# A change to a kernel

A Trainium2 kernel in Tile for eight cores. Each change is traced through the code before it is run; then its result is given, and at the end why.

## The inputs

From the reference program:

~~~python
D_MODEL = 2048
BATCH = 1
SEQ = 128
DEPTH = 2
DEC_BATCH = 1
DEC_SEQ = 256
PAST_LEN = 128
GRID_W = 64
EXPAND = 2
E_MIX = EXPAND * D_MODEL
E_A = E_MIX // 2
E_B = E_MIX - E_A
HEAD_DIM = 128
N_HEADS_A = E_A // HEAD_DIM
NA_ROWS = 8
NA_COLS = 16
NA_QB = 16
NA_KS = NA_QB + NA_COLS
SHORT_CONV = 3
E_C = E_MIX
CONF_CONV = 31
N_EVEN = (DEPTH + 1) // 2
N_ODD = DEPTH // 2
ALPHA = (2.0 * DEPTH) ** 0.25
BETA = (8.0 * DEPTH) ** -0.25
LN_EPS = 1e-5
NEG_BIG = -1e30
kernel_name = "hybrid_natten_shortconv_conformer_dit_step"
_drawn_inputs = setup_float32
def setup_float32(seed: int = 0) -> dict:
    key = jax.random.key(0)
    ks = jax.random.split(key, 24)
    f32 = jnp.float32
    nrm = lambda k, s: jax.random.normal(k, s, f32)
    return {
        "x_prompt": nrm(ks[0], (BATCH, SEQ, D_MODEL)),
        "x_sample": nrm(ks[1], (DEC_BATCH, DEC_SEQ, D_MODEL)),
        "cache_k": nrm(ks[2], (DEC_BATCH, N_EVEN, PAST_LEN, N_HEADS_A, HEAD_DIM)),
        "cache_v": nrm(ks[3], (DEC_BATCH, N_EVEN, PAST_LEN, N_HEADS_A, HEAD_DIM)),
        "c": nrm(ks[4], (DEC_BATCH, D_MODEL)),
        "c_ctx": nrm(ks[5], (D_MODEL,)),
        "w_ada": nrm(ks[6], (DEPTH, D_MODEL, 3 * D_MODEL)) * D_MODEL ** -0.5,
        "b_ada": nrm(ks[7], (DEPTH, 3 * D_MODEL)) * 0.01,
        "ln_g": 1.0 + 0.01 * nrm(ks[8], (DEPTH, D_MODEL)),
        "ln_b": 0.01 * nrm(ks[9], (DEPTH, D_MODEL)),
        "w_in_even": nrm(ks[10], (N_EVEN, D_MODEL, 4 * E_A + 4 * E_B)) * D_MODEL ** -0.5,
        "conv_short_w": nrm(ks[11], (N_EVEN, SHORT_CONV, E_B)) * SHORT_CONV ** -0.5,
        "rpb": 0.02 * nrm(ks[12], (N_EVEN, N_HEADS_A, 2 * NA_ROWS - 1, 2 * NA_COLS - 1)),
        "w_out_even": nrm(ks[13], (N_EVEN, E_MIX, D_MODEL)) * (E_MIX ** -0.5) * BETA,
        "w_in_odd": nrm(ks[14], (N_ODD, D_MODEL, 3 * E_C)) * D_MODEL ** -0.5,
        "conv_conf_w": nrm(ks[15], (N_ODD, CONF_CONV, E_C)) * CONF_CONV ** -0.5,
        "conv_conf_b": 0.01 * nrm(ks[16], (N_ODD, E_C)),
        "ln_conf_g": 1.0 + 0.01 * nrm(ks[17], (N_ODD, E_C)),
        "ln_conf_b": 0.01 * nrm(ks[18], (N_ODD, E_C)),
        "w_out_odd": nrm(ks[19], (N_ODD, E_C, D_MODEL)) * (E_C ** -0.5) * BETA,
    }
def setup_float32(seed=0):
    import zlib
    import numpy as np
    out = dict(_drawn_inputs(seed))
    spreads = {}
    factors = {'cache_k': 4.48,
     'cache_v': 4.059,
     'b_ada': 5.251,
     'ln_g': 12.908,
     'ln_b': 12.911,
     'rpb': 200.0,
     'conv_conf_b': 23.292,
     'ln_conf_g': 200.0,
     'ln_conf_b': 200.0}
    for name, (base, spread) in spreads.items():
        noise = np.random.default_rng([zlib.crc32(name.encode()), seed]).standard_normal(out[name].shape)
        drawn = base * np.exp(spread * noise) if base else spread * noise
        out[name] = __import__('jax').numpy.asarray(drawn.astype(out[name].dtype))
    for name, factor in factors.items():
        out[name] = (out[name] * factor).astype(out[name].dtype)
    return out
def setup_inputs():
    return {k: jnp.asarray(v).astype(jnp.bfloat16) for k, v in setup_float32(0).items()}
~~~

## The kernel

This version passes the check below. Parts that the changes do not touch are left out, as marked.

~~~python
import numpy as np
import concourse.bass as bass
from concourse import mybir
BF = mybir.dt.bfloat16
F32 = mybir.dt.float32
ALU = mybir.AluOpType
ACT = mybir.ActivationFunctionType
AX = mybir.AxisListType
GROUPS = [list(range(8))]
CORES = ("core_a", "core_b", "hbm")
ALPHA = 4.0 ** 0.25
EPS = 1e-5
NEG = -1e30
def input_shard_spec():
    return {
        "cache_k": (None, None, None, CORES, None),
        "cache_v": (None, None, None, CORES, None),
        "rpb": (None, CORES, None, None),
        "conv_short_w": (None, None, CORES),
        "conv_conf_w": (None, None, CORES),
        "conv_conf_b": (None, CORES),
# ... lines 22 to 25 left out
def _const_bf():
    ident = np.eye(128, dtype=np.float32)
    sel = np.zeros((128, 2, 32), np.float32)
# ... lines 29 to 32 left out
    rev = np.zeros((128, 2, 128), np.float32)
    for l in range(2):
        for j in range(64):
            rev[j, l, l * 64 + 63 - j] = 1.0
    mask = np.zeros((128, 64), np.float32)
    for j in range(64):
        cq = 63 - j
        s = min(max(cq - 8, 0), 48)
# ... lines 41 to 47 stand in the diff
        for f in range(4):
            chan[4 * c + f, c] = 1.0
            back[4 * c + 3 - f, f, c] = 1.0
    return np.concatenate(
        [ident, sel.reshape(128, 64), rev.reshape(128, 256), mask, chan, back.reshape(128, 128), ones], axis=1
    )
def _const_f32():
    avg = np.zeros((128, 128), np.float32)
    for a in range(128):
        for b in range(128):
            if a % 16 == b % 16:
                avg[a, b] = 1.0 / 2048
    return np.concatenate([avg, np.eye(128, dtype=np.float32)], axis=1)
def kernel(tc, ins, outs):
# ... lines 62 to 64 left out
    cb_d = nc.inline_tensor(_const_bf().astype(ml_dtypes.bfloat16), name="consts_bf")
    cf_d = nc.inline_tensor(_const_f32(), name="consts_f32")
    with ExitStack() as es:
        wp = es.enter_context(tc.tile_pool(name="w", bufs=6))
        w2 = es.enter_context(tc.tile_pool(name="w2", bufs=4))
        sb = es.enter_context(tc.tile_pool(name="sb", bufs=1))
        tp = es.enter_context(tc.tile_pool(name="tp", bufs=2))
        dr = es.enter_context(tc.tile_pool(name="dr", bufs=1, space=bass.MemoryType.DRAM))
        pm = es.enter_context(tc.tile_pool(name="pm", bufs=4, space=bass.MemoryType.PSUM))
        pa = es.enter_context(tc.tile_pool(name="pa", bufs=2, space=bass.MemoryType.PSUM))
        pt = es.enter_context(tc.tile_pool(name="pt", bufs=2, space=bass.MemoryType.PSUM))
# ... lines 76 to 79 left out
        def psum_aux():
            return pa.tile([128, 512], F32, name="aux", tag="aux")
        def psum_tr():
            return pt.tile([128, 1024], BF, name="tr", tag="tr")
        class Group:
# ... lines 85 to 91 left out
            def send(self, src, slot=None, repeat=None, rearrange=None, sizes=None):
                dst, r = slot or self.reserve()
                n = self.cc.remote_dma_broadcast_einops(
                    dst, src, remote_sem=r, repeat=repeat, rearrange=rearrange, sizes=sizes
# ... lines 96 to 101 left out
        def dap(src, pattern, off=0):
            return bass.AP(src.tensor, src.offset + off, pattern)
        x_in = {"S": ins["x_sample"], "P": ins["x_prompt"]}
        TT = {"S": 256, "P": 128}
        CH = (("S", 0), ("S", 1), ("P", 0))
        crow = sb.tile([32, 128], BF, name="crow")
        nc.scalar.dma_start(out=crow[0:16, :], in_=ins["c"][:, :].rearrange("o (k p) -> (o k) p", p=128))
        nc.scalar.dma_start(out=crow[16:32, :], in_=ins["c_ctx"][:].rearrange("(k p) -> k p", p=128))
        cb = sb.tile([128, 673], BF, name="cb")
        nc.scalar.dma_start(out=cb[:, 0:128], in_=cb_d[:, 0:128])
        ident = cb[:, 0:128]
        sel = cb[:, 128:192].rearrange("p (i c) -> p i c", i=2)
        rev = cb[:, 192:448].rearrange("p (i c) -> p i c", i=2)
# ... lines 115 to 121 stand in the diff
            nc.sync.dma_start(
                out=t[:, 8 * h : 8 * h + 8, :],
                in_=src2d[h * 1024 : h * 1024 + 1024, bass.ds(start, 256)].rearrange("(k p) c -> p k c", p=128),
            )
        def load_cols(t, src2d, start):
            nc.sync.dma_start(
                out=t[:], in_=src2d[:, bass.ds(start, 256)].rearrange("(k p) c -> p k c", p=128)
            )
        def wtile():
            return wp.tile([128, 16, 256], BF, name="w", tag="w")
# ... lines 132 to 134 left out
        w_ada = ins["w_ada"]
        we = ins["w_in_even"][0]
        ada = {}
        ada[0, 0] = w2tile()
        load_cols(ada[0, 0], w_ada[0], pid * 256)
        xcol = {}
        for st, mt in (("P", 1), ("S", 2)):
            t = sb.tile([128, mt, 256], BF, name=f"xcol{st}")
            nc.sync.dma_start(out=t[:], in_=x_in[st][0, :, own].rearrange("(m p) c -> p m c", p=128))
            xcol[st] = t
        brow = sb.tile([12, 128], BF, name="brow")
        bview = ins["b_ada"][:, :].rearrange("l (q r) -> (l q) r", q=3)
        nc.sync.dma_start(out=brow[:], in_=bview[:, own].rearrange("a (j c) -> j a c", j=2))
        ada[0, 1] = w2tile()
        load_half(ada[0, 1], w_ada[0], pid * 256 + 2048, 0)
        load_half(ada[0, 1], w_ada[0], pid * 256 + 2048, 1)
        wseg = {"q": wtile(), "k": wtile()}
        load_cols(wseg["q"], we, pid * 256)
        mhalf = sb.tile([128, 4], F32, name="mhalf")
        nc.gpsimd.memset(mhalf[:], -0.5)
# ... lines 155 to 160 stand in the diff
        )
        for n, k in enumerate(("conv_conf_b", "ln_conf_g", "ln_conf_b")):
# ... lines 163 to 174 stand in the diff
            nc.gpsimd.tensor_copy(sel4[:, :, f, :, f], ident.rearrange("p (i c) -> p i c", i=4))
        wpad = sb.tile([128, 4, 40], BF, name="wpad")
        nc.gpsimd.memset(wpad[:], 0.0)
        ups = {}
        for st in ("S", "P"):
            ups[st] = sb.tile([128, 2, TT[st] + 2], BF, name=f"up{st}")
            for e in (0, TT[st] + 1):
                nc.gpsimd.memset(ups[st][:, :, e : e + 1], 0.0)
        tps = psum_tr()
        nc.tensor.transpose(tps[:, 0:32], crow[:], ident[0:32, 0:32])
        cT = sb.tile([128, 32], F32, name="cT")
        nc.vector.tensor_copy(cT[:], tps[:, 0:32])
        cth = sb.tile([128, 32], F32, name="cth")
        nc.scalar.activation(cth[:], cT[:], ACT.Tanh, scale=0.5)
        cs2 = sb.tile([128, 32], F32, name="cs2")
        nc.vector.scalar_tensor_tensor(cs2[:], cth[:], 1.0, cT[:], ALU.add, ALU.mult)
        sc = sb.tile([128, 16, 2], BF, name="sc")
        nc.vector.tensor_scalar(
# ... lines 193 to 196 left out
            ALU.mult,
        )
        def ada_mm(l, q, ps, col, halves=(0, 1), js=(0, 1)):
# ... lines 200 to 209 left out
        def ada_out(l, q, ps, col, name, plus=0.0):
            t = sb.tile([128, 2, 2], F32, name=name)
            nc.vector.scalar_tensor_tensor(
                t[:],
                ps[:, col : col + 4].rearrange("p (j s) -> p j s", j=2),
                plus,
                bT[:, :, 3 * l + q : 3 * l + q + 1].broadcast_to([128, 2, 2]),
                ALU.add,
                ALU.add,
            )
            return t
        psA = psum_aux()
        ada_mm(0, 0, psA, 0)
        tps = psum_tr()
        nc.tensor.transpose(tps[:, 0:12], brow[:], ident[0:12, 0:12])
        bT = sb.tile([128, 2, 6], F32, name="bT")
# ... lines 226 to 233 stand in the diff
                        xT[st][:, (j * mt + m) * 128 : (j * mt + m) * 128 + 128],
# ... lines 235 to 240 stand in the diff
        hT = {}
        hloc = {}
        for st, ci in (("P", 1), ("S", 0)):
            T = TT[st]
            loc = sb.tile([128, 2, T], BF, name=f"hloc{st}")
            hloc[st] = loc
            for j in range(2):
                if st == "P":
                    nc.vector.tensor_scalar(
                        loc[:, j, :],
                        xT[st][:, j * T : j * T + T],
                        scale0[:, j, ci : ci + 1],
                        shift0[:, j, ci : ci + 1],
                        ALU.mult,
                        ALU.add,
                    )
                else:
                    nc.scalar.activation(
                        loc[:, j, :],
                        xT[st][:, j * T : j * T + T],
                        ACT.Identity,
# ... lines 262 to 288 stand in the diff
        for st in ("P", "S"):
# ... lines 290 to 304 stand in the diff
                out=xres[:, n, :],
                in_=x_in[st][0, bass.ds(pid * 16 + m * 128, 16), :].rearrange("p (b c) -> b p c", b=8),
            )
        gb_t = sb.tile([128, 4, 256], BF, name="gb_t")
        for n, k in enumerate(("ln_g", "ln_b")):
            for l in range(2):
                src = ins[k][l, :]
# ... lines 312 to 353 stand in the diff
            pT = sb.tile([128, 22], F32, name="pT")
            nc.vector.tensor_copy(pT[:], tps[:, 0:22])
            pT2 = sb.tile([128, 8], F32, name="pT2")
            nc.vector.tensor_scalar(pT2[:], tps[:, 14:22], 0.5, None, ALU.mult)
            for h in range(2):
                nc.vector.tensor_tensor(
                    rpbT[:, h, :, :],
                    rpbT[:, h, :, :],
                    maskc[0:64, :].unsqueeze(1).broadcast_to([64, 7, 64]),
                    ALU.add,
                )
            tps = psum_tr()
            for h in range(2):
# ... lines 367 to 373 stand in the diff
        def proj(st, w, hk, mid=None):
            T = TT[st]
            ps = psum_mm()
            for j in range(2):
                for kt in range(16):
                    nc.tensor.matmul(
                        ps[:, j * T : j * T + T],
                        w[:, kt, j * 128 : j * 128 + 128],
                        hk(st, kt),
                        start=kt == 0,
                        stop=kt == 15,
                    )
                if j == 0 and mid:
                    mid()
            return ps[:, 0 : 2 * T].rearrange("p (j t) -> p j t", j=2)
        def act(st, name, dt=BF, shape=None, tag=None):
            T = TT[st]
            return sb.tile(shape or [128, 2, T], dt, name=f"{name}{st}", tag=f"{tag or name}{st}")
        E = {"S": {}, "P": {}}
        def do_q(st):
            ps = proj(st, wseg["q"], h0)
            E[st]["q"] = act(st, "q")
            nc.scalar.activation(E[st]["q"][:], ps, ACT.Copy, scale=128.0**-0.5)
        def do_k(st):
            ps = proj(st, wseg["k"], h0)
            E[st]["k"] = act(st, "k")
            nc.vector.tensor_copy(E[st]["k"][:], ps)
        def do_v(st):
            mt = TT[st] // 128
# ... lines 403 to 421 left out
            nc.vector.scalar_tensor_tensor(E[st]["ga"][:], th[:], 1.0, ps, ALU.add, ALU.mult)
# ... lines 423 to 427 left out
        def do_xin(st, mid=None):
# ... lines 429 to 431 left out
            nc.vector.tensor_tensor(up[:, :, 1 : T + 1], ps, E[st]["cg"][:], ALU.mult)
# ... lines 433 to 450 left out
        def do_gb(st, mid=None):
            E[st]["gbp"] = proj(st, wseg["gb"], h0, mid)
        def do_gbe(st):
# ... lines 454 to 458 left out
            nc.vector.scalar_tensor_tensor(sg[:], th[:], 1.0, ps, ALU.add, ALU.mult)
            nc.vector.scalar_tensor_tensor(cv[:], sg[:], 0.5, cv[:], ALU.mult, ALU.mult)
        def do_bg(st):
            ps = proj(st, wseg["bg"], h0)
            nc.vector.tensor_tensor(E[st]["o"][:, 2:4, :], ps, E[st]["cv"][:], ALU.mult)
        A = {}
        def att_scores(st, h):
            nk = 3 if st == "S" else 1
            K = nk * 128
            e = E[st]
            for m in range(TT[st] // 128):
                ps = psum_aux()
                qm = e["q"][:, h, m * 128 : m * 128 + 128]
                if st == "S":
                    for l in range(2):
                        rq = 2 * m + l
                        nc.tensor.matmul(
                            ps[:, 0:256],
                            rev[0:64, l, :],
                            rpbT[:, h, 3 - rq : 7 - rq, :].rearrange("p a b -> p (a b)"),
                            start=l == 0,
                            stop=False,
                        )
                    nc.tensor.matmul(ps[:, 0:256], qm, e["k"][:, h, :], start=False, stop=True)
                    nc.tensor.matmul(ps[:, 256:384], qm, kcT[:, h, :], start=True, stop=True)
                else:
                    nc.tensor.matmul(ps[:, 0:128], qm, e["k"][:, h, :], start=True, stop=True)
                mx = tp.tile([128, 1], F32, name="mx")
                nc.vector.tensor_reduce(mx[:], ps[:, 0:K], axis=AX.X, op=ALU.max, negate=True)
# ... lines 488 to 493 stand in the diff
                nc.vector.tensor_scalar(pn[:, 0:K], pe[:, 0:K], rc[:], None, ALU.mult)
                A[st, h, m] = pn
        def att_trans(st, h):
            nk = 3 if st == "S" else 1
            K = nk * 128
            pT_ = act(st, f"pT{h}", shape=[128, nk, TT[st]])
            A[st, h] = pT_
            for m in range(TT[st] // 128):
                tps = psum_tr()
                for b in range(nk):
                    nc.tensor.transpose(
                        tps[:, b * 128 : b * 128 + 128], A[st, h, m][:, b * 128 : b * 128 + 128], ident
                    )
                nc.vector.tensor_copy(
                    pT_[:, :, m * 128 : m * 128 + 128],
                    tps[:, 0:K].rearrange("p (b q) -> p b q", b=nk),
                )
        def att_pv(st, h):
            T = TT[st]
            nk = 3 if st == "S" else 1
            e = E[st]
            po = psum_aux()
            for b in range(nk):
                if b < T // 128:
                    vv = e["v"][:, b, h * 128 : h * 128 + 128]
                else:
                    vv = vc[:, h * 128 : h * 128 + 128]
                nc.tensor.matmul(po[:, 0:T], vv, A[st, h][:, b, :], start=b == 0, stop=b == nk - 1)
            nc.vector.scalar_tensor_tensor(
                e["o"][:, h, :], po[:, 0:T], 0.5, e["ga"][:, h, :], ALU.mult, ALU.mult
# ... lines 524 to 527 left out
        def out_proj(o, tok, wo, group, mid=None):
            part = tp.tile([128, 2048], BF, name="part")
# ... lines 530 to 548 left out
        def ln_sum(recv, gate, res):
# ... lines 550 to 562 left out
            nc.vector.tensor_tensor(z[:], ps[:, 0:256], gate, ALU.mult)
            nc.vector.scalar_tensor_tensor(
                z[:], res, ALPHA, z[:], ALU.mult, ALU.add, accum_out=s[:, 0:1]
# ... lines 566 to 569 left out
        def ln_stat(z, s):
            pst = psum_aux()
            nc.tensor.matmul(pst[:, 0:2], avg, s[:], start=True, stop=True)
            t = tp.tile([128, 4], F32, name="t")
            nc.vector.tensor_tensor(t[:, 0:2], pst[:, 0:2], epsr[:], ALU.add)
            nc.vector.scalar_tensor_tensor(
                t[:, 2:3], t[:, 0:1], t[:, 0:1], t[:, 1:2], ALU.mult, ALU.subtract, reverse1=True
            )
            nc.gpsimd.tensor_tensor(t[:, 3:4], t[:, 2:3], mhalf[:, 0:1], ALU.pow)
            return t
        def ln_apply(out, z, t, g, b):
            tmp = tp.tile([128, 256], F32, name="tmp")
# ... lines 582 to 595 stand in the diff
            def vv(q):
                return va[:, :, q, :].rearrange("p s j -> p j s")
            nc.vector.tensor_copy(vv(0), gate0[:])
            nc.vector.tensor_tensor(vv(1), sc1[:], g0, ALU.mult)
            nc.vector.tensor_tensor(sc1[:], sc1[:], b0, ALU.mult)
            nc.vector.tensor_tensor(vv(2), sc1[:], sh1[:], ALU.add)
            nc.vector.tensor_copy(vv(3), gate1[:])
            vb = sb.tile([128, 16], BF, name="vb")
            nc.vector.tensor_copy(vb[:], va[:].rearrange("p s q j -> p (s q j)"))
            return vb
        def vec_gather(vb):
            tps = psum_tr()
            nc.tensor.transpose(tps[0:16, 0:128], vb[:], ident)
            vrow = sb.tile([16, 128], BF, name="vrow")
            nc.vector.tensor_copy(vrow[:], tps[0:16, 0:128])
# ... lines 611 to 615 left out
            for n, st in enumerate(("S", "P")):
                for q, name in enumerate(("gate0", "A", "B", "gate1")):
# ... lines 618 to 622 left out
        def b_mod(n, z, t):
            st, m = CH[n]
            hbs[n] = tp.tile([128, 256], BF, name="hb")
            ln_apply(hbs[n][:], z, t, vec["A", st], vec["B", st])
        def b_send(n):
            st, m = CH[n]
            hb = hbs[n]
            tps = psum_tr()
            for i in range(2):
                nc.tensor.transpose(
                    tps[:, i * 128 : i * 128 + 128], hb[:, i * 128 : i * 128 + 128], ident
                )
            loc = tp.tile([128, 256], BF, name="hl1")
            nc.scalar.activation(loc[:], tps[:, 0:256], ACT.Copy)
# ... lines 637 to 639 left out
        def h1(st, kt):
            b, hf = kt // 2, kt % 2
            lo = hf * 128 + b * 16
            return hT1[st][:, :, :, lo : lo + 16]
        wct = {}
        cw_left = [(ct, i) for ct in range(4) for i in range(4)]
        def cw(n, eng=nc.vector):
            for _ in range(min(n, len(cw_left))):
                conv_weights(*cw_left.pop(0), eng)
        def conv_weights(ct, i, eng):
            if i == 0:
                t = w2.tile([128, 4608], BF, name="w2", tag="w2")
                wct[ct] = t[:].rearrange("p (i d c g) -> p i d c g", i=4, d=9, c=32)
            eng.tensor_tensor(
                wct[ct][:, i],
                wexp[:, 4 * ct + i, :].rearrange("p (d g) -> p d g", d=9).unsqueeze(2).broadcast_to([128, 9, 32, 4]),
# ... lines 656 to 667 stand in the diff
        do_v("S")
        tps = psum_tr()
        for h in range(2):
            nc.tensor.transpose(tps[:, h * 128 : h * 128 + 128], E["P"]["k"][:, h, :], ident)
        kv = sb.tile([128, 2, 256], BF, name="kv")
        nc.vector.tensor_copy(kv[:, 0, :], tps[:, 0:256])
# ... lines 674 to 696 stand in the diff
        wo_e = []
        for half in range(2):
            t = wtile()
            nc.sync.dma_start(
                out=t[:].rearrange("p a b -> p (a b)").rearrange("p (k c) -> p k c", k=2),
                in_=ins["w_out_even"][0, bass.ds(pid * 256 + half * 2048, 256), :].rearrange(
# ... lines 703 to 705 left out
            wo_e.append(t)
        wo_even = wo_view(wo_e)
        nc.sync.dma_start(
            out=vt[:].rearrange("p s q c -> p (s q c)"), in_=dap(src, [[2048, 8], [0, 16], [1, 2048]])
# ... lines 710 to 716 left out
        hT1["S"] = sb.tile([128, 2, 8, 256], BF, name="h1S", tag="hTS")
        ga = Group([rcv[0][:], rcv[1][:], hT1["S"][:, 0], hT1["S"][:, 1], rcv[2][:]])
        grp["bS"] = ga
        r0 = out_proj(E["S"]["o"], 0, wo_even, ga)
        for h in range(2):
            att_pv("P", h)
        cw(1)
        r1 = out_proj(E["S"]["o"], 128, wo_even, ga)
        zs0 = ln_sum(r0, vec["gate0", "S"], xres[:, 0, :])
        do_cg("P")
        t0 = ln_stat(*zs0)
        b_mod(0, zs0[0], t0)
        zs1 = ln_sum(r1, vec["gate0", "S"], xres[:, 1, :])
        do_xin("P", lambda: b_send(0))
        t1 = ln_stat(*zs1)
        b_mod(1, zs1[0], t1)
# ... lines 733 to 735 left out
        b_keep(0, zs0[0], t0)
        do_bg("P")
        b_keep(1, zs1[0], t1)
        r2 = out_proj(E["P"]["o"], 0, wo_even, ga)
        cw(2)
        wod = ins["w_in_odd"][0]
# ... lines 742 to 747 stand in the diff
        for half in range(2):
            t = wtile()
            nc.sync.dma_start(
                out=t[:].rearrange("p a b -> p (a b)").rearrange("p (k c) -> p k c", k=2),
                in_=ins["w_out_odd"][0, half * 256 : half * 256 + 256, :].rearrange(
# ... lines 753 to 755 left out
            wo_o.append(t)
# ... lines 757 to 759 left out
        uc = sb.tile([128, 4, 384], BF, name="uc", tag="pT1S")
        sq = sb.tile([128, 4, 384], BF, name="sq", tag="sgS")
# ... lines 762 to 764 left out
        def odd_a(st, half, mid=None):
            return proj(st, wod_t[f"a{half}"], h1, mid)
        def odd_b(st, half, psa, mid=None):
            psb = proj(st, wod_t[f"b{half}"], h1, mid)
            th = act(st, "th", F32)
            nc.scalar.activation(th[:], psb, ACT.Tanh, scale=0.5)
            nc.vector.scalar_tensor_tensor(
                u[:, 2 * half : 2 * half + 2, OFF[st] : OFF[st] + TT[st]], th[:], 1.0, psa, ALU.add, ALU.mult
# ... lines 773 to 780 stand in the diff
            nc.vector.scalar_tensor_tensor(
                g[:, 2 * half : 2 * half + 2, OFF[st] : OFF[st] + TT[st]], th[:], 1.0, ps, ALU.add, ALU.mult
            )
        def to_phase(ct):
            ps = psum_mm()
            uf = u[:, ct, :].rearrange("p (s f) -> p f s", f=4)
            for i in range(4):
                for f in range(4):
                    nc.tensor.matmul(
                        ps[:, i * 96 : i * 96 + 96],
                        sel4[:, i, f].rearrange("p c f -> p (c f)"),
# ... lines 792 to 795 left out
            pv = ps[:, 0:384].rearrange("p (i s) -> p i s", i=4)
            up = uph[:, 4 * ct : 4 * ct + 4, :]
            nc.vector.tensor_copy(up[:, :, 4:40], pv[:, :, 0:36])
            nc.scalar.activation(up[:, :, 40:76], pv[:, :, 28:64], ACT.Copy)
            nc.vector.tensor_copy(up[:, :, 84:116], pv[:, :, 64:96])
        def conv(ct):
            ps = psum_mm()
            for i in range(4):
                ub = uph[:, 4 * ct + i, :].rearrange("p (b s) -> p b s", b=3)
                for d in range(9):
                    nc.tensor.matmul(
                        ps[:, i * 96 : i * 96 + 96],
                        wct[ct][:, i, d].rearrange("p c g -> p (c g)"),
# ... lines 809 to 812 left out
            nc.vector.tensor_tensor(
                uv[:, 4 * ct : 4 * ct + 4, :],
                ps[:, 0:384].rearrange("p (i s) -> p i s", i=4),
                bph[:, 4 * ct : 4 * ct + 4].unsqueeze(2).broadcast_to([128, 4, 96]),
                ALU.add,
            )
        def from_phase(ct):
            ps = psum_mm()
            pf = ps[:, 0:384].rearrange("p (s f) -> p f s", f=4)
            for f in range(4):
                for i in range(4):
                    nc.tensor.matmul(
                        pf[32 * i : 32 * i + 32, f, :],
                        back[:, f, :],
                        uv[:, 4 * ct + i, :],
# ... lines 828 to 831 left out
            nc.scalar.activation(uc[:, ct, :], ps[:, 0:384], ACT.Copy)
            nc.vector.tensor_tensor(sq[:, ct, :], uc[:, ct, :], uc[:, ct, :], ALU.mult)
        def stats_send():
            pst = psum_aux()
            for m in range(3):
                for n, src in enumerate((uc, sq)):
                    for ct in range(4):
# ... lines 839 to 845 stand in the diff
            sl = sb.tile([128, 6], F32, name="sl")
            nc.vector.tensor_copy(sl[:], pst[:, 0:6])
            grp["bP"].send(sl[:], repeat="R p f -> S p R f")
        def stats():
            tot = sb.tile([128, 3, 2], F32, name="tot")
# ... lines 851 to 904 stand in the diff
        sr = sb.tile([128, 8, 6], F32, name="sr")
        grp["bP"] = Group([hT1["P"][:, 0], sr[:]])
        pa_ = odd_a("S", 0)
        zs2 = ln_sum(r2, vec["gate0", "P"], xres[:, 2, :])
        cw(1)
        odd_b("S", 0, pa_, lambda: None)
        t2 = ln_stat(*zs2)
        b_mod(2, zs2[0], t2)
        pa_ = odd_a("S", 1, lambda: b_send(2))
        b_keep(2, zs2[0], t2)
        cw(2)
        odd_b("S", 1, pa_)
        cw(2)
        pa_ = odd_a("P", 0)
        cw(1)
        odd_b("P", 0, pa_)
        cw(1)
# ... lines 922 to 926 left out
        cw(2)
        to_phase(2)
        conv(1)
        cw(16)
        to_phase(3)
        from_phase(0)
        conv(2)
# ... lines 934 to 946 stand in the diff
        odd_gate("P")
        odd_gate("S", (0, 1))
        odd_g("S", 1)
        odd_gate("S", (2, 3))
        fS = w2tile().rearrange("p k c -> p (k c)").rearrange("p (m b f) -> p m b f", m=2, b=8)
        fP = w2tile().rearrange("p k c -> p (k c)")[:, 0:2048].rearrange("p (m b f) -> p m b f", m=1, b=8)
        fin = {"S": fS, "P": fP}
        go = Group([rcv[2][:], rcv[0][:], rcv[1][:], fP[:, 0], fS[:, 0], fS[:, 1]])
        r2 = out_proj(o, 256, wo_odd, go)
        r0 = out_proj(o, 0, wo_odd, go)
# ... lines 957 to 967 stand in the diff
~~~

## The check

Each version is built for the chip and then run in the instruction-level simulator with its race detector on. The run must end, and the outputs must be finite and agree with the reference within bounds. A version can fail by a data race, a semaphore race, a deadlock, NaN or inf, wrong values, a read of memory that it has not written, or a refusal by the build. The simulator fills memory that was never written with NaN and refuses most reads of bytes that still belong to an earlier tile. Tile gives a tile its slot at its first write; tiles of one tag take their slots in the order in which the code first writes them, while other ready work may be reordered; a deadlock over slots is found when the kernel is built.

## Change 1, to the kernel above

~~~diff
--- before.py
+++ after.py
@@ -41,7 +41,7 @@
         for ck in range(64):
             if not (s <= ck < s + 16):
                 mask[j, ck] = NEG
-    ones = np.ones((128, 1), np.float32)
+    ones = np.full((128, 1), 1.0 / 4096, np.float32)
     chan = np.zeros((128, 32), np.float32)
     back = np.zeros((128, 4, 32), np.float32)
     for c in range(32):
@@ -115,7 +115,7 @@
         maskc = cb[:, 448:512]
         chan = cb[:, 512:544]
         back = cb[:, 544:672].rearrange("p (g c) -> p g c", g=4)
-        ones_bf = cb[:, 672:673]
+        avg_bf = cb[:, 672:673]
         pid = nc.sync.partition_id()
         own = bass.ds(pid * 256, 256)
         def load_half(t, src2d, start, h):
@@ -155,6 +155,12 @@
         epsr = sb.tile([128, 2], F32, name="epsr")
         nc.gpsimd.memset(epsr[:, 0:1], 0.0)
         nc.gpsimd.memset(epsr[:, 1:2], EPS)
+        bconf = sb.tile([4, 128], BF, name="bconf")
+        nc.gpsimd.dma_start(out=bconf[:], in_=ins["conv_conf_b"][0].rearrange("(j c) -> j c", j=4))
+        crow31 = sb.tile([124, 128], BF, name="crow31")
+        nc.gpsimd.dma_start(
+            out=crow31[:], in_=ins["conv_conf_w"][0].rearrange("k (t c) -> t k c", t=4)
+        )
         prow = sb.tile([22, 128], BF, name="prow")
         nc.gpsimd.dma_start(
             out=prow[0:6, :], in_=ins["conv_short_w"][0].rearrange("k (j c) -> j k c", j=2)
@@ -163,12 +169,6 @@
             nc.gpsimd.dma_start(
                 out=prow[10 + 4 * n : 14 + 4 * n, :], in_=ins[k][0].rearrange("(j c) -> j c", j=4)
             )
-        crow31 = sb.tile([124, 128], BF, name="crow31")
-        nc.gpsimd.dma_start(
-            out=crow31[:], in_=ins["conv_conf_w"][0].rearrange("k (t c) -> t k c", t=4)
-        )
-        bconf = sb.tile([4, 128], BF, name="bconf")
-        nc.gpsimd.dma_start(out=bconf[:], in_=ins["conv_conf_b"][0].rearrange("(j c) -> j c", j=4))
         sel4 = sb.tile([128, 4, 4, 32, 4], BF, name="sel4")
         nc.gpsimd.memset(sel4[:], 0.0)
         for f in range(4):
@@ -226,8 +226,9 @@
         nc.vector.tensor_copy(bT[:].rearrange("p j q -> p (j q)"), tps[:, 0:12])
         shift0 = ada_out(0, 0, psA, 0, "shift0")
         xT = {}
+        xTt = psum_tr()
         for st, mt in (("P", 1), ("S", 2)):
-            xT[st] = psum_tr()
+            xT[st] = xTt[:, 0:256] if st == "P" else xTt[:, 256:768]
             for j in range(2):
                 for m in range(mt):
                     nc.tensor.transpose(
@@ -235,6 +236,42 @@
                         xcol[st][:, m, j * 128 : j * 128 + 128],
                         ident,
                     )
+        tps = psum_tr()
+        nc.tensor.transpose(tps[:, 0:4], bconf[:], ident[0:4, 0:4])
+        pTb = sb.tile([128, 4], BF, name="pTb")
+        nc.vector.tensor_copy(pTb[:], tps[:, 0:4])
+        nc.tensor.transpose(tps[:, 4:128], crow31[:], ident[0:124, 0:124])
+        nc.vector.tensor_scalar(
+            wpad[:, :, 4:35], tps[:, 4:128].rearrange("p (t k) -> p t k", t=4), 0.5, None, ALU.mult
+        )
+        wexp = sb.tile([128, 16, 36], BF, name="wexp")
+        bph = sb.tile([128, 16], F32, name="bph")
+        def conv_params(hf):
+            ps = psum_aux()
+            for n in range(8):
+                g = 8 * hf + n
+                for f in range(4):
+                    st_ = sel4[:, g % 4, f].rearrange("p c f -> p (c f)")
+                    nc.tensor.matmul(
+                        ps[:, n * 37 : n * 37 + 36],
+                        st_,
+                        wpad[:, g // 4, f : f + 36],
+                        start=f == 0,
+                        stop=f == 3,
+                    )
+                for f in range(4):
+                    st_ = sel4[:, g % 4, f].rearrange("p c f -> p (c f)")
+                    nc.tensor.matmul(
+                        ps[:, n * 37 + 36 : n * 37 + 37],
+                        st_,
+                        pTb[:, g // 4 : g // 4 + 1],
+                        start=f == 0,
+                        stop=f == 3,
+                    )
+            pv = ps[:, 0:296].rearrange("p (g k) -> p g k", g=8)
+            nc.vector.tensor_copy(wexp[:, 8 * hf : 8 * hf + 8, :], pv[:, :, 0:36])
+            nc.vector.tensor_copy(bph[:, 8 * hf : 8 * hf + 8], pv[:, :, 36])
+        conv_params(0)
         psA = psum_aux()
         ada_mm(0, 1, psA, 4)
         scale0 = ada_out(0, 1, psA, 4, "scale0", 1.0)
@@ -262,27 +299,6 @@
                         bias=shift0[:, j, ci : ci + 1],
                         scale=scale0[:, j, ci : ci + 1],
                     )
-        nc.scalar.dma_start(out=cb[:, 128:673], in_=cb_d[:, 128:673])
-        kc = sb.tile([128, 256], BF, name="kc")
-        nc.scalar.dma_start(out=kc[:], in_=ins["cache_k"][0, 0].rearrange("l h d -> l (h d)"))
-        vc = sb.tile([128, 256], BF, name="vc")
-        nc.scalar.dma_start(out=vc[:], in_=ins["cache_v"][0, 0].rearrange("l h d -> l (h d)"))
-        rpbT = sb.tile([64, 2, 7, 64], BF, name="rpbT")
-        rp = ins["rpb"]
-        for h in range(2):
-            src = rp[0, h]
-            nc.scalar.dma_start(
-                out=rpbT[:, h, :, :],
-                in_=bass.AP(src.tensor, h * 465 + 4 * 31 + 15 - 63, [[1, 64], [31, 7], [1, 64]]),
-            )
-        cf = sb.tile([128, 256], F32, name="cf")
-        nc.scalar.dma_start(out=cf[:], in_=cf_d[:, :])
-        avg = cf[:, 0:128]
-        identf = cf[:, 128:256]
-        for n, k in enumerate(("ln_g", "ln_b")):
-            nc.sync.dma_start(
-                out=prow[6 + 2 * n : 8 + 2 * n, :], in_=ins[k][0, own].rearrange("(j c) -> j c", j=2)
-            )
         for st in ("P", "S"):
             hT[st] = sb.tile([128, 8, 2 * TT[st]], BF, name=f"hT{st}", tag=f"hT{st}")
         grp["h"] = Group([hT["P"][:], hT["S"][:]])
@@ -290,15 +306,43 @@
             grp["h"].send(hloc[st][:].rearrange("p j t -> p (j t)"), repeat="R p f -> S p R f")
         nc.gpsimd.memset(wseg["k"][0:1, 0, 0:1], 0.0)
         load_cols(wseg["k"], we, pid * 256 + 2048)
-        for name, s in (("v", 2), ("ga", 3), ("cg", 5), ("xin", 6)):
+        nc.sync.dma_start(out=cb[:, 128:673], in_=cb_d[:, 128:673])
+        kc = sb.tile([128, 256], BF, name="kc")
+        nc.sync.dma_start(out=kc[:], in_=ins["cache_k"][0, 0].rearrange("l h d -> l (h d)"))
+        vc = sb.tile([128, 256], BF, name="vc")
+        nc.sync.dma_start(out=vc[:], in_=ins["cache_v"][0, 0].rearrange("l h d -> l (h d)"))
+        rpbT = sb.tile([64, 2, 7, 64], BF, name="rpbT")
+        rp = ins["rpb"]
+        for h in range(2):
+            src = rp[0, h]
+            nc.sync.dma_start(
+                out=rpbT[:, h, :, :],
+                in_=bass.AP(src.tensor, h * 465 + 4 * 31 + 15 - 63, [[1, 64], [31, 7], [1, 64]]),
+            )
+        cf = sb.tile([128, 256], F32, name="cf")
+        nc.sync.dma_start(out=cf[:], in_=cf_d[:, :])
+        avg = cf[:, 0:128]
+        identf = cf[:, 128:256]
+        for n, k in enumerate(("ln_g", "ln_b")):
+            nc.sync.dma_start(
+                out=prow[6 + 2 * n : 8 + 2 * n, :], in_=ins[k][0, own].rearrange("(j c) -> j c", j=2)
+            )
+        def load_seg(name, n):
             wseg[name] = wtile()
-            load_cols(wseg[name], we, pid * 256 + s * 2048)
-        for l, q in ((0, 2), (1, 0), (1, 1), (1, 2)):
+            load_cols(wseg[name], we, pid * 256 + n * 2048)
+        def load_ada(l, q):
             ada[l, q] = w2tile()
             load_cols(ada[l, q], w_ada[l], pid * 256 + q * 2048)
-        for name, s in (("gb", 7), ("bg", 4)):
-            wseg[name] = wtile()
-            load_cols(wseg[name], we, pid * 256 + s * 2048)
+        load_seg("v", 2)
+        load_seg("ga", 3)
+        load_ada(0, 2)
+        load_ada(1, 0)
+        load_seg("cg", 5)
+        load_ada(1, 1)
+        load_ada(1, 2)
+        load_seg("xin", 6)
+        load_seg("gb", 7)
+        load_seg("bg", 4)
         xres = sb.tile([128, 3, 256], BF, name="xres")
         for n, (st, m) in enumerate(CH):
             nc.sync.dma_start(
@@ -312,42 +356,6 @@
                 nc.sync.dma_start(
                     out=gb_t[:, 2 * n + l, :], in_=dap(src, [[256, 8], [0, 16], [1, 256]])
                 )
-        def conv_params():
-            tps = psum_tr()
-            nc.tensor.transpose(tps[:, 0:4], bconf[:], ident[0:4, 0:4])
-            pTb = sb.tile([128, 4], BF, name="pTb")
-            nc.vector.tensor_copy(pTb[:], tps[:, 0:4])
-            tps = psum_tr()
-            nc.tensor.transpose(tps[:, 0:124], crow31[:], ident[0:124, 0:124])
-            nc.vector.tensor_scalar(
-                wpad[:, :, 4:35], tps[:, 0:124].rearrange("p (t k) -> p t k", t=4), 0.5, None, ALU.mult
-            )
-            wexp = sb.tile([128, 16, 36], BF, name="wexp")
-            bph = sb.tile([128, 16], F32, name="bph")
-            for hf in range(2):
-                ps = psum_aux()
-                for n in range(8):
-                    g = 8 * hf + n
-                    for f in range(4):
-                        nc.tensor.matmul(
-                            ps[:, n * 37 : n * 37 + 36],
-                            sel4[:, g % 4, f].rearrange("p c f -> p (c f)"),
-                            wpad[:, g // 4, f : f + 36],
-                            start=f == 0,
-                            stop=f == 3,
-                        )
-                    for f in range(4):
-                        nc.tensor.matmul(
-                            ps[:, n * 37 + 36 : n * 37 + 37],
-                            sel4[:, g % 4, f].rearrange("p c f -> p (c f)"),
-                            pTb[:, g // 4 : g // 4 + 1],
-                            start=f == 0,
-                            stop=f == 3,
-                        )
-                pv = ps[:, 0:296].rearrange("p (g k) -> p g k", g=8)
-                nc.vector.tensor_copy(wexp[:, 8 * hf : 8 * hf + 8, :], pv[:, :, 0:36])
-                nc.vector.tensor_copy(bph[:, 8 * hf : 8 * hf + 8], pv[:, :, 36])
-            return wexp, bph
         def params():
             tps = psum_tr()
             nc.tensor.transpose(tps[:, 0:22], prow[:], ident[0:22, 0:22])
@@ -367,7 +375,9 @@
                 nc.tensor.transpose(tps[:, h * 128 : h * 128 + 128], kc[:, h * 128 : h * 128 + 128], ident)
             kcT = sb.tile([128, 2, 128], BF, name="kcT")
             nc.vector.tensor_copy(kcT[:].rearrange("p h l -> p (h l)"), tps[:, 0:256])
-            return pT, pT2, kcT
+            pT4 = sb.tile([128, 8], F32, name="pT4")
+            nc.vector.tensor_scalar(pT4[:], pT2[:], 0.5, None, ALU.mult)
+            return pT, pT2, pT4, kcT
         def h0(st, kt):
             T = TT[st]
             return hT[st][:, kt // 2, (kt % 2) * T : (kt % 2) * T + T]
@@ -488,6 +498,11 @@
                 pe = tp.tile([128, 384], BF, name="pe")
                 sm = tp.tile([128, 1], F32, name="sm")
                 nc.scalar.activation(pe[:, 0:K], ps[:, 0:K], ACT.Exp, bias=mx[:], accum_out=sm[:])
+                A[st, h, m] = pe, sm
+        def att_probs(st, h):
+            K = 384 if st == "S" else 128
+            for m in range(TT[st] // 128):
+                pe, sm = A[st, h, m]
                 rc = tp.tile([128, 1], F32, name="rc")
                 nc.vector.reciprocal(rc[:], sm[:])
                 pn = tp.tile([128, 384], BF, name="pn")
@@ -582,14 +597,14 @@
             nc.vector.scalar_tensor_tensor(tmp[:], z[:], t[:, 0:1], g, ALU.subtract, ALU.mult)
             nc.vector.scalar_tensor_tensor(out, tmp[:], t[:, 3:4], b, ALU.mult, ALU.add)
         vec = {}
-        def ada_rest():
+        def ada_rest(part):
             psB = psum_aux()
-            for n, (l, q) in enumerate(((0, 2), (1, 0), (1, 1), (1, 2))):
+            for n, (l, q) in enumerate((((0, 2), (1, 0)), ((1, 1), (1, 2)))[part]):
                 ada_mm(l, q, psB, 4 * n)
-            gate0 = ada_out(0, 2, psB, 0, "gate0")
-            sh1 = ada_out(1, 0, psB, 4, "sh1")
-            sc1 = ada_out(1, 1, psB, 8, "sc1", 1.0)
-            gate1 = ada_out(1, 2, psB, 12, "gate1")
+            if part == 0:
+                return ada_out(0, 2, psB, 0, "gate0"), ada_out(1, 0, psB, 4, "sh1")
+            return ada_out(1, 1, psB, 0, "sc1", 1.0), ada_out(1, 2, psB, 4, "gate1")
+        def ada_vec(gate0, sh1, sc1, gate1):
             va = sb.tile([128, 2, 4, 2], F32, name="va")
             g0 = pT[:, 6:8].unsqueeze(2).broadcast_to([128, 2, 2])
             b0 = pT[:, 8:10].unsqueeze(2).broadcast_to([128, 2, 2])
@@ -656,12 +671,12 @@
                 chan.unsqueeze(1).unsqueeze(3).broadcast_to([128, 9, 32, 4]),
                 ALU.mult,
             )
-        wexp, bph = conv_params()
+        conv_params(1)
         uph = sb.tile([128, 16, 120], BF, name="uph")
         nc.gpsimd.memset(uph[:], 0.0)
         do_q("P")
         do_q("S")
-        pT, pT2, kcT = params()
+        pT, pT2, pT4, kcT = params()
         do_k("P")
         do_k("S")
         do_v("P")
@@ -674,23 +689,32 @@
         nc.vector.tensor_copy(kv[:, 1, :], E["P"]["v"][:, 0, :])
         kvf = sb.tile([128, 8, 512], BF, name="kvf", tag="g8")
         do_ga("P")
+        g0_, sh_ = ada_rest(0)
         do_ga("S")
+        cw(1)
         att_scores("S", 0)
+        att_probs("S", 0)
         do_cg("S")
-        vb = ada_rest()
+        cw(2)
+        vb = ada_vec(g0_, sh_, *ada_rest(1))
         att_trans("S", 0)
         att_scores("S", 1)
+        att_probs("S", 1)
         do_xin("S")
+        cw(1)
         att_pv("S", 0)
         att_trans("S", 1)
         do_cv("S")
         do_gb("S")
         cw(1)
         att_pv("S", 1)
+        for h in range(2):
+            att_scores("P", h)
+        for h in range(2):
+            att_probs("P", h)
         vt, src = vec_gather(vb)
         do_gbe("S")
-        for h in range(2):
-            att_scores("P", h)
+        cw(1)
         do_bg("S")
         for h in range(2):
             att_trans("P", h)
@@ -742,6 +766,8 @@
         wod_t = {}
         for key, off in (("a0", 0), ("b0", 4096), ("a1", 256), ("b1", 4352), ("g0", 8192), ("g1", 8448)):
             wod_t[key] = wtile()
+            if key == "b1":
+                nc.gpsimd.memset(wod_t[key][0:1, 0, 0:1], 0.0)
             for half in range(2):
                 load_half(wod_t[key], wod, pid * 512 + off, half)
         wo_o = []
@@ -773,8 +799,8 @@
             )
         def odd_g(st, half):
             odd_g_ev(st, half, odd_g_mm(st, half))
-        def odd_g_mm(st, half):
-            return proj(st, wod_t[f"g{half}"], h1)
+        def odd_g_mm(st, half, mid=None):
+            return proj(st, wod_t[f"g{half}"], h1, mid)
         def odd_g_ev(st, half, ps):
             th = act(st, "th", F32)
             nc.scalar.activation(th[:], ps, ACT.Tanh, scale=0.5)
@@ -839,7 +865,7 @@
                         nc.tensor.matmul(
                             pst[:, 2 * m + n : 2 * m + n + 1],
                             src[:, ct, m * 128 : m * 128 + 128],
-                            ones_bf,
+                            avg_bf,
                             start=ct == 0,
                             stop=ct == 3,
                         )
@@ -851,54 +877,59 @@
             nc.vector.tensor_reduce(
                 tot[:].rearrange("p m n -> p (m n)"), sr[:].rearrange("p r f -> p f r"), axis=AX.X, op=ALU.add
             )
-            nc.vector.tensor_scalar(tot[:], tot[:], 1.0 / 4096, None, ALU.mult)
             va = sb.tile([128, 3, 2], F32, name="vas")
             nc.vector.tensor_tensor(va[:, :, 0:1], tot[:, :, 0:1], tot[:, :, 0:1], ALU.mult)
             nc.vector.scalar_tensor_tensor(
                 va[:, :, 1:2], tot[:, :, 1:2], EPS, va[:, :, 0:1], ALU.add, ALU.subtract
             )
-            nc.gpsimd.tensor_tensor(tot[:, :, 1], va[:, :, 1], mhalf[:, 0:3], ALU.pow)
-            return tot
-        def spread(tot):
+            mr = sb.tile([128, 2, 3], BF, name="mr")
+            nc.vector.tensor_copy(mr[:, 0, :], tot[:, :, 0])
+            nc.gpsimd.tensor_tensor(mr[:, 1, :], va[:, :, 1], mhalf[:, 0:3], ALU.pow)
+            return mr
+        def spread(mr):
             ms = []
             for n in range(2):
                 ps = psum_aux()
                 for m in range(3):
                     nc.tensor.matmul(
                         ps[:, m * 128 : m * 128 + 128],
-                        tot[:, m, n : n + 1].broadcast_to([128, 128]),
-                        identf,
+                        mr[:, n, m : m + 1].broadcast_to([128, 128]),
+                        ident,
                         start=True,
                         stop=True,
                     )
-                ms.append(ps)
-            rs = sb.tile([128, 384], BF, name="rs")
-            nc.scalar.activation(rs[:], ms[1][:, 0:384], ACT.Copy)
-            return ms[0], rs
+                t = sb.tile([128, 384], BF, name=f"ms{n}")
+                nc.scalar.activation(t[:], ps[:, 0:384], ACT.Copy)
+                ms.append(t)
+            return ms
         th2 = sb.tile([128, 4, 384], BF, name="th2", tag="pT0S")
         def odd_norm(st, mean, rs):
             s = slice(OFF[st], OFF[st] + TT[st])
             for ct in range(4):
-                v = uc[:, ct, s]
-                nc.vector.tensor_tensor(v, v, mean[:, s], ALU.subtract)
-                nc.vector.tensor_tensor(v, v, rs[:, s], ALU.mult)
-                nc.vector.tensor_scalar(
-                    v, v, pT2[:, ct : ct + 1], pT2[:, 4 + ct : 5 + ct], ALU.mult, ALU.add
+                nc.vector.tensor_tensor(uc[:, ct, s], uc[:, ct, s], mean[:, s], ALU.subtract)
+            for ct in range(4):
+                nc.vector.tensor_tensor(uc[:, ct, s], uc[:, ct, s], rs[:, s], ALU.mult)
+                nc.scalar.activation(
+                    th2[:, ct, s], uc[:, ct, s], ACT.Tanh, bias=pT2[:, 4 + ct : 5 + ct], scale=pT2[:, ct : ct + 1]
                 )
-                nc.scalar.activation(th2[:, ct, s], v, ACT.Tanh)
+                nc.scalar.activation(
+                    sq[:, ct, s], uc[:, ct, s], ACT.Identity, bias=pT4[:, 4 + ct : 5 + ct], scale=pT4[:, ct : ct + 1]
+                )
         def odd_gate(st, cts=(0, 1, 2, 3)):
             s = slice(OFF[st], OFF[st] + TT[st])
             for ct in cts:
-                v = uc[:, ct, s]
-                nc.vector.scalar_tensor_tensor(v, v, 0.5, g[:, ct, s], ALU.mult, ALU.mult)
-                nc.vector.scalar_tensor_tensor(o[:, ct, s], th2[:, ct, s], 1.0, v, ALU.add, ALU.mult)
+                nc.vector.tensor_tensor(g[:, ct, s], sq[:, ct, s], g[:, ct, s], ALU.mult)
+            for ct in cts:
+                nc.vector.scalar_tensor_tensor(
+                    o[:, ct, s], th2[:, ct, s], 1.0, g[:, ct, s], ALU.add, ALU.mult
+                )
         def final(n, z, t, group):
             st, m = CH[n]
             yo = tp.tile([128, 256], BF, name="hb")
             ln_apply(yo[:], z, t, gb_t[:, 1, :], gb_t[:, 3, :])
             group.send(yo[:], repeat="R (b p) f -> S (R p) b f", sizes={"p": 16})
             dst = outs[1] if st == "S" else outs[0]
-            nc.sync.dma_start(
+            return lambda: nc.sync.dma_start(
                 out=dst[0, m * 128 : m * 128 + 128, :], in_=fin[st][:, m].rearrange("p b f -> p (b f)")
             )
         hT1["P"] = sb.tile([128, 1, 8, 256], BF, name="h1P", tag="hTP")
@@ -934,13 +965,14 @@
         from_phase(1)
         conv(3)
         from_phase(2)
-        odd_g("P", 0)
         from_phase(3)
-        stats_send()
+        pm_ = odd_g_mm("P", 0, stats_send)
+        odd_g_ev("P", 0, pm_)
         odd_g("P", 1)
         tot = stats()
-        pm_ = odd_g_mm("S", 0)
-        mean, rs = spread(tot)
+        ms = []
+        pm_ = odd_g_mm("S", 0, lambda: ms.extend(spread(tot)))
+        mean, rs = ms
         odd_norm("P", mean, rs)
         odd_norm("S", mean, rs)
         odd_g_ev("S", 0, pm_)
@@ -957,11 +989,19 @@
         zs2 = ln_sum(r2, vec["gate1", "P"], y1[:, 2, :])
         def last_p():
             t2 = ln_stat(*zs2)
-            final(2, zs2[0], t2, go)
+            final(2, zs2[0], t2, go)()
         r1 = out_proj(o, 128, wo_odd, go, last_p)
         zs0 = ln_sum(r0, vec["gate1", "S"], y1[:, 0, :])
         t0 = ln_stat(*zs0)
-        final(0, zs0[0], t0, go)
+        store0 = final(0, zs0[0], t0, go)
         zs1 = ln_sum(r1, vec["gate1", "S"], y1[:, 1, :])
         t1 = ln_stat(*zs1)
-        final(1, zs1[0], t1, go)
+        store1 = final(1, zs1[0], t1, go)
+        mark = nc.gpsimd.memset(mhalf[0:1, 3:4], 0.0)
+        tc.add_manual_dep(
+            store0().ins,
+            mark.ins.name,
+            mybir.DependencyInfo(mybir.DependencyClass.Sync, mybir.DependencyReason.DATA),
+            reason="the last gather goes first",
+        )
+        store1()
~~~

### Trace

1. Hunks in order.
- `ones` becomes 1/4096, renamed `avg_bf` (`cb` column 672).
- `bconf` and `crow31` load before `prow`.
- `xT["P"]` and `xT["S"]` share one `tr` tile.
- `conv_params` is split: half 0 before `scale0`, half 1 at the old call.
- Constant and cache loads go from the scalar to the sync queue, after the `k` load; segment and `ada` loads are interleaved (tags `w`, `w2`).
- `pT4` is new. `att_scores` is split into scores and `att_probs`. `ada_rest` gets two parts and `ada_vec`.
- More `cw` calls; P scores move up.
- A memset precedes the `b1` load. `odd_g_mm` takes `mid`.
- Stats use `mr` (bf16); `spread` returns two SBUF tiles; `odd_norm` and `odd_gate` use `sq`.
- Final stores are deferred, with a manual dependency on `mark`.

2. Do the shared transposes overlap? P has mt=1: columns 0..127 and 128..255 of `xTt[:, 0:256]`. S has mt=2: (j*2+m)*128 gives 0, 128, 256, 384 inside `xTt[:, 256:768]`, so the last byte is 1535 of 2048. Every run is even and 4-byte aligned, which satisfies the transpose pairing. A 2-byte transpose clears bits, not data, so earlier blocks stay.

3. The readers of that bank now differ: vector for P (`nc.vector.tensor_scalar`), scalar for S (`nc.scalar.activation`). Read against read on one bank × quadrant is a collision by the Trainium skill's PSUM page. Both accesses go through the single tile `xTt`, and Tile serializes any two-engine same-bank pair within a tensor. The split into two views does not change the tensor, so an order exists.

4. `tr` has two slots. Tiles in order: `crow` transpose, `brow` transpose, `xTt`, then the `conv` `tps`. `xTt` takes the slot of the first; `tps` takes the second after the `bT` copy. `xTt` is released by `hloc`, which needs `scale0`, which needs PE work only. No cycle follows.

5. Does early `conv_params(0)` read anything unwritten? It reads `sel4` (memset plus copies from `ident`, columns 0..127, loaded first), `wpad` (memset, then columns 4..34) and `pTb`. The largest wpad slice is f=3: 3..38, under 40. `tps[:, 0:4]` and `tps[:, 4:128]` are disjoint; column 4 starts at byte 8. For n=7 the aux columns are 259..294 and 295, within 296. Each accumulation group finishes before the next `start`, so bit clearing harms nothing. Half 1 gives g=8..15 and fills `wexp` 8..15. No read of columns 128 and up of `cb` is in it; `sel4` is a separate tile from `sel`.

6. `aux` slots: psA, conv ps, psA again. The first psA is read by `shift0` before the third is written. Fine.

7. Sync queue order: k, rest of `cb`, kc, vc, rpbT, cf, prow, v, ga, ada02, ada10, cg, ada11, ada12, xin, gb, bg. Tag `w` has 6 slots: q,k,v,ga,cg,xin; gb waits for `do_q`, bg for `do_k`. Tag `w2` has 4: ada00, ada01, ada02, ada10; ada11 waits for `ada_mm(0, 0...)` and ada12 for `ada_mm(0, 1...)`. None of those readers needs a later load: q, k, `kcT`, `prow` all come before. No cycle. `maskc`, `chan`, `rev` first reads (`params`, `cw`, `att_scores`) come after their load in code.

8. `w2` with the new `cw` calls: wct[0] is tile 7 and needs the slot of ada02. The first `cw(1)` stands after `g0_, sh_ = ada_rest(0)`, which reads ada02 and ada10. Had it stood before, there would be a cycle. Counts: 1, 2, 1 gives three more of ct=0 after the first, ending at i=3; the old `cw(1)` after `do_gb` starts ct=1 in the slot of ada10, also free. ct=2 and ct=3 need ada11 and ada12, read by `ada_rest(1)` much earlier. `min(n, len(cw_left))` bounds the total at 16. fS and fP still follow wct[3] and take the slots freed by `conv(0)` and `conv(1)`.

9. `ada_rest(0)` writes columns 0..3 and 4..7 and reads 0 and 4; part 1 the same for (1,1) and (1,2). The call `ada_vec(g0_, sh_, *ada_rest(1))` binds gate0, sh1, sc1, gate1 in that order. `pT` is assigned earlier. The body of `ada_mm` is left out but its arguments keep their form.

10. `att_probs` with `tp` at two buffers: S leaves two pe/sm pairs (m=0,1), consumed at once. P leaves h=0 and h=1, again two, before both probs calls. `pn`: S,0 has two, read by `att_trans("S", 0)` before S,1 makes two; `att_trans("S", 1)` precedes those of P. Never three live. The tuple in `A[st, h, m]` is replaced before the transposes.

11. Does the `b1` memset hang gpsimd? Tile 14 of `w` needs the release of tile 8, `bg`, last read by `do_bg("P")`, which precedes in code and depends on no later pool work. The two DMAs then overwrite the memset element, a tracked order. Tiles a1 before it and g0 after it keep first-write order.

12. Statistics: pst = sum/4096 per core, exact in bf16 (2^-12); summing 8 cores gives the mean over 4096 channels, so the dropped multiply matches. `va` is E[x²]+eps−mean². `mr[:, 0, :]` is [128,3] and the pow output [128,3], matching `mhalf[:, 0:3]`, whose column 3 alone `mark` touches. In `spread` both operands are bf16, out[i,j]=mr[j]. The mean is now bf16; rs was already rounded so. The channel mean is small against the spread, so 2^-8 relative error in it is slight.

13. Callbacks: `stats_send` runs between j=0 and j=1 of a proj in another bank; uc and sq for ct=3 are written by `from_phase(3)` first. bP slot order stays `b_send(2)` then `sl`. `ms` receives two items before `mean, rs = ms`, and `tot` is made before that proj.

14. Gate algebra: old v = x·g/2+b/2, o=(tanh v+1)·(v/2·gate). New `sq` = x·pT2/2 + bias pT4 = v/2 since `pT4` is 0.5·`pT2`; product equal. `sq` is overwritten after the stats matmuls read it, ordered by Tile. `g` in place has the same access pattern on both sides. S half 1 of g is written by `odd_g("S", 1)` before `odd_gate("S", (2, 3))`.

15. Stores: `final` returns a lambda that closes over its own st, m. Stores 0 and 1 still read `fin["S"]` after their sends in code. Could the manual edge form a cycle? The convention is a dependent instruction first and the awaited name second; by its data `mark` depends only on the first memset of `mhalf`, never on a store. Even read the other way, store0 does not wait for `mark`. The lines by which `send` marks its destination are left out.

16. Space: `ms1` replaces `rs`; `ms0` adds 768 bytes, `mr` and `pT4` under 100. Small; the total cannot be formed.

17. Weighing: no place led to a failure. The riskiest new access is the first early `cw(1)` write into the `w2` slot, closed by `g0_, sh_ = ada_rest(0)` before it; next is the two-engine read of `xTt`, closed by its being one tensor. The remaining doubt lies in the manual dependency and the unseen space total. The forecast is a pass.

Verdict before the run: it passes the check (chance of passing: 84 in 100).

### Result

The version passed the check.

## Why change 1 passed

A near version deadlocked:

~~~text
concourse.bass_interp.DeadlockException: Deadlock detected!
Tile tr_225 (needed by I-226, InstMatmult from kernel.py::239) is waiting for a slot of tag 'tr' (without tag= or offset=, a tile's tag is its name) of pool 'pt' (bufs=2); all of that tag's slots are held by tr_217, tr_220.
If the tiles on a line above must be live at the same time, raise bufs= for their tag or give some of them another tag.
Core 0, ins I-228, InstTensorCopy from kernel.py::241 deadlocked waiting for instruction I-226, InstMatmult from kernel.py::239 to complete in instruction I-228
[cut]
~~~

From that version to this one:

~~~diff
--- before.py
+++ after.py
@@ -227,6 +227,7 @@
         shift0 = ada_out(0, 0, psA, 0, "shift0")
         xT = {}
+        xTt = psum_tr()
         for st, mt in (("P", 1), ("S", 2)):
-            xT[st] = psum_tr()
+            xT[st] = xTt[:, 0:256] if st == "P" else xTt[:, 256:768]
             for j in range(2):
                 for m in range(mt):
@@ -240,8 +241,7 @@
         pTb = sb.tile([128, 4], BF, name="pTb")
         nc.vector.tensor_copy(pTb[:], tps[:, 0:4])
-        tps = psum_tr()
-        nc.tensor.transpose(tps[:, 0:124], crow31[:], ident[0:124, 0:124])
+        nc.tensor.transpose(tps[:, 4:128], crow31[:], ident[0:124, 0:124])
         nc.vector.tensor_scalar(
-            wpad[:, :, 4:35], tps[:, 0:124].rearrange("p (t k) -> p t k", t=4), 0.5, None, ALU.mult
+            wpad[:, :, 4:35], tps[:, 4:128].rearrange("p (t k) -> p t k", t=4), 0.5, None, ALU.mult
         )
         wexp = sb.tile([128, 16, 36], BF, name="wexp")
~~~

The tightest place is tag `tr` of pool `pt`, with `bufs=2`, once the bias transposes and `conv_params(0)` stand before `scale0`. The x transposes stay live until `hloc`, whose writes need `scale0`. `scale0` needs the second `psA`, and tag `aux` is first written in code order, so that `psA` comes after the `ps` of `conv_params(0)`. That `ps` needs `wpad` and `pTb`, which come out of the next `tr` tile.

With `xTt = psum_tr()` both streams share one slot: 256 + 512 = 768 of 1024 columns. The other slot is free for `tps` once `bT` is copied, and `tps[:, 4:128]` keeps `crow31` in that same tile, so no further slot is asked for.

The near version called `psum_tr()` per stream. Its message says `tr_225` waits while `tr_217` and `tr_220` hold both slots; these are the P and S tiles, the two asked for just before. By the hunk's line numbers, line 239 is the `bconf` transpose (`I-226`) and line 241 the copy to `pTb` (`I-228`), which waits for it. The `crow31` transpose comes after both, so its edit does not remove this wait. The build-time slot rule, from the message and the stated Tile rules, decides the case: tiles needed at once must not exceed `bufs`. Separate x tiles with only the `crow31` edit: not run.

On a chip. No chip run of this version is shown, and a pass in the simulator leaves that open.

The trace in hindsight. Step 4 decided it: one slot for `xTt`, the other for `tps`. Its reason is false: "which needs PE work only". `scale0` is written by `nc.vector`, and its `psA` follows the `ps` of `conv_params(0)`, which needs the vector writes of `pTb` and `wpad`. That is the chain which closed in the near version; step 17 did not rank it among the risks.

Step 11: "The two DMAs then overwrite the memset element" is false; one does, since element `[0:1, 0, 0:1]` lies in half 0 and the other load fills rows 8 to 15.

Step 8's "Had it stood before, there would be a cycle" is unsupported: the matmuls of `ada_rest(0)` that free the slot are not shown to need anything that `cw` writes, and step 7 itself accepts loads that stand in code before the readers that free their slots (`gb` before `do_q`).

Step 15 guessed the edge's direction and rested partly on the left-out `send`; step 12 guessed that the mean is small. The pass settles the doubts over the manual dependency and the space total.

To carry over. When work that needs a new PSUM tile is moved between the write of long-lived tiles of that tag and their readers, count the tag's live tiles against `bufs`. Follow what those readers need through every engine and through the first-write order of other tags.
